# A change to a kernel

A Trainium2 kernel in raw Bass. Each change is traced through the code before it is run; then its result is given, and at the end why.

## The inputs

From the reference program:

~~~python
D_MODEL = 2048
BATCH = 1
SEQ = 512
DEPTH = 1
DEC_BATCH = 8
DEC_SEQ = 1
PAST_LEN = 4096
PAGE_SIZE = 128
D_HG = D_MODEL // 2
D_NSA = D_MODEL - D_HG
HG_DK = 128
HG_DV = 128
HG_HEADS = D_HG // HG_DK
HG_CHUNK = 32
NSA_DH = 64
NSA_HEADS = D_NSA // NSA_DH
NSA_KV_HEADS = 4
NSA_GROUP = NSA_HEADS // NSA_KV_HEADS
KV_DIM = NSA_KV_HEADS * NSA_DH
CMP_L = 32
CMP_D = 16
CMP_R = CMP_L // CMP_D
CMP_HID = 2 * NSA_DH
SLC_L = 64
N_SEL = 16
WINDOW = 512
SLC_QBLK = 16
WIN_QBLK = 128
D_IN = 4 * D_HG + 2 * D_NSA + 6 * KV_DIM + 3 * NSA_HEADS
ALPHA = (2.0 * DEPTH) ** 0.25
BETA = (8.0 * DEPTH) ** -0.25
LN_EPS = 1e-5
RMS_EPS = 1e-6
FORCED_SCORE = 1e4
kernel_name = 'hymba_hgrn2_nsa_decode_step'
_drawn_inputs = setup_inputs
def setup_inputs(seed: int = 0) -> dict:
    key = jax.random.key(seed)
    ks = jax.random.split(key, 16)
    nrm = jax.random.normal
    f32 = jnp.float32
    n_pages = PAST_LEN // PAGE_SIZE
    n_pool = (DEC_BATCH * n_pages * 5) // 4
    win_buf = min(WINDOW, PAST_LEN)
    x_prompt = nrm(ks[0], (BATCH, SEQ, D_MODEL), f32)
    x_sample = nrm(ks[1], (DEC_BATCH, DEC_SEQ, D_MODEL), f32)
    cache_kv = nrm(ks[2], (DEPTH, n_pool, PAGE_SIZE, 4, NSA_KV_HEADS, NSA_DH), f32)
    cache_win = nrm(ks[3], (DEPTH, DEC_BATCH, win_buf, 2, NSA_KV_HEADS, NSA_DH), f32)
    state_hgrn = 0.5 * nrm(ks[4], (DEPTH, DEC_BATCH, HG_HEADS, HG_DK, HG_DV), f32)
    page_table = jax.random.permutation(ks[5], n_pool)[:DEC_BATCH * n_pages].reshape(DEC_BATCH, n_pages).astype(jnp.int32)
    w_in = nrm(ks[6], (DEPTH, D_MODEL, D_IN), f32) * D_MODEL ** -0.5
    hg_lb = nrm(ks[7], (DEPTH + 1, D_HG), f32)
    hg_norm_g = 1.0 + 0.02 * nrm(ks[8], (DEPTH, D_HG), f32)
    cmp_w1 = nrm(ks[9], (DEPTH, 2, CMP_L, NSA_DH, CMP_HID), f32) * (CMP_L * NSA_DH) ** -0.5
    cmp_w2 = nrm(ks[10], (DEPTH, 2, CMP_HID, NSA_DH), f32) * CMP_HID ** -0.5
    cmp_pe = 0.5 * nrm(ks[11], (DEPTH, 2, CMP_L, NSA_DH), f32)
    w_out = nrm(ks[12], (DEPTH, D_MODEL, D_MODEL), f32) * (BETA * D_MODEL ** -0.5)
    ln_g = 1.0 + 0.02 * nrm(ks[13], (DEPTH, D_MODEL), f32)
    ln_b = 0.02 * nrm(ks[14], (DEPTH, D_MODEL), f32)
    return {'x_prompt': x_prompt, 'x_sample': x_sample, 'cache_kv': cache_kv, 'cache_win': cache_win,
            'state_hgrn': state_hgrn, 'page_table': page_table, 'w_in': w_in, 'hg_lb': hg_lb,
            'hg_norm_g': hg_norm_g, 'cmp_w1': cmp_w1, 'cmp_w2': cmp_w2, 'cmp_pe': cmp_pe,
            'w_out': w_out, 'ln_g': ln_g, 'ln_b': ln_b}
def setup_inputs(seed=0):
    import zlib
    import numpy as np
    out = dict(_drawn_inputs(seed))
    spreads = {}
    factors = {'cache_kv': 7.487, 'hg_norm_g': 8.0, 'ln_g': 2.755, 'ln_b': 2.788}
    for name, (base, spread) in spreads.items():
        noise = np.random.default_rng([zlib.crc32(name.encode()), seed]).standard_normal(out[name].shape)
        drawn = base * np.exp(spread * noise) if base else spread * noise
        out[name] = jnp.asarray(drawn.astype(out[name].dtype))
    for name, factor in factors.items():
        out[name] = (out[name] * factor).astype(out[name].dtype)
    return out
~~~

## The kernel

This version passes the check below. Parts that the changes do not touch are left out, as marked.

~~~python
from contextlib import ExitStack
import numpy as np
import concourse.bass as bass
from concourse import mybir
F32 = mybir.dt.float32
I32 = mybir.dt.int32
U32 = mybir.dt.uint32
ALU = mybir.AluOpType
ACT = mybir.ActivationFunctionType
AX_X = mybir.AxisListType.X
P = 128
D = 2048
KT = D // P
SEQ = 512
NB = 8
T = SEQ + NB
TH = T // 2
NQT = SEQ // P
HG = 8
KVH, G, DH = 4, 4, 64
CL, CD = 32, 16
# ... lines 22 to 26 left out
PSUB = SEQ // CD
PCMP = PSUB - 1
NBLK = PAST // SL
WIN = 512
LEVELS = (64, 32, 16, 8, 4, 2, 1)
NLEV = len(LEVELS) + 1
SCALE = DH ** -0.5
# ... lines 34 to 41 left out
C_ID, C_ONE, C_CAUS = 0, 128, 256
# ... lines 43 to 49 left out
C_EPS = C_OWN + 256
# ... lines 51 to 92 left out
    def sem(name):
        made.append(nc.alloc_semaphore(prefix + name))
        return made[-1]
    ctx.callback(release)
    return sem
class Leads:
    def __init__(self, *sems):
        self.sems = sems
    def give(self, eng):
        for s in self.sems:
            eng.sem_inc(s, 1)
    def after(self, eng, s, n):
        eng.wait_ge(s, n + any(s is x for x in self.sems))
def hgrn_phase(nc, io, keep):
    const, masks, oT = keep["const"], keep["masks"], keep["oT"]
    cst = lambda a, n: const[:, a:a + n]
    ident, ones = cst(C_ID, P), cst(C_ONE, P)
    with ExitStack() as ctx:
        sb = lambda name, shape, dt=F32: ctx.enter_context(nc.sbuf_tensor(name, shape, dt))
        ps = lambda name, shape: ctx.enter_context(nc.psum_tensor(name, shape, F32))
        sem = _semaphores(nc, ctx)
# ... lines 114 to 119 left out
        hp = sb("hp", [P, 4])
# ... lines 121 to 125 left out
        X = [sb(f"X{L}", [P, SEQ]) for L in LEVELS]
# ... lines 127 to 137 left out
        x_in, par_in = sem("x_in"), sem("par_in")
# ... lines 139 to 147 left out
        kd_t, kd_e, ds = sem("kd_t"), sem("kd_e"), sem("ds")
# ... lines 149 to 153 left out
        leads = Leads(st, o_e, lnm, fk, fin, at, st_out, new_out)
        after = leads.after
        block = ctx.enter_context(nc.Block())
        @block.gpsimd
        def _(pool):
            leads.give(pool)
        @block.sync
        def _(sp):
# ... lines 162 to 166 left out
            for a in range(4):
                sp.dma_start(xT[:, 4 * a:4 * a + 4], io["xT"][:, 4 * a:4 * a + 4]).then_inc(x_in, 16)
            sp.dma_start(w[1], io["w_in"][1]).then_inc(w_in[1], 16)
            def load(h, js):
                for j in js:
                    after(sp, proj, 4 * h + j - 1)
                    sp.dma_start(w[j % 2], io["w_in"][bass.ds(4 * h + j, 1)]
                                 .rearrange("a p k e -> p (a k) e")).then_inc(w_in[j % 2], 16)
            def states(h, last):
                after(sp, st, 4 * h + 4)
                sp.dma_start(io["hgrn_prompt"][bass.ds(h, 1)].rearrange("a k v -> k (a v)"),
                             St[:, 3, :]).then_inc(st_out, 16)
                after(sp, snew, h + 1)
                sp.dma_start(io["hgrn_sample"][:, bass.ds(h, 1)].rearrange("b a k v -> k (b a) v"),
# ... lines 181 to 183 left out
            def load_state(h):
                sp.dma_start(Sold[:], io["state"][:, bass.ds(h, 1)]
# ... lines 186 to 196 left out
        def _(pe):
# ... lines 198 to 209 left out
            def turn_values(h):
# ... lines 211 to 213 left out
                for c in range(NQT):
                    mm = nc.tensor.transpose(pM[:, c, :], hi[:, c * P:(c + 1) * P], ident)
                mm.then_inc(v_t, 1)
                after(pe, fk, h + 1)
                nc.tensor.transpose(pO[0:NB, 0:P], kT[:, SEQ:T], ident)
                nc.tensor.transpose(pO[0:NB, P:2 * P], hi[:, SEQ:T], ident).then_inc(s_t, 1)
            def turn_decayed(h):
                after(pe, kd_r, h + 1)
                after(pe, v_e, h + 1)
                for c in range(NQT):
                    mm = nc.tensor.transpose(pM[:, c, :], kd[:, c * P:(c + 1) * P], ident)
# ... lines 225 to 231 left out
            def state_terms(h):
# ... lines 233 to 235 left out
                mm.then_inc(ds, 1)
            def levels(h, c):
# ... lines 238 to 243 left out
                cols = slice(c * P, (c + 1) * P)
                for n in range(NLEV):
                    left, right = (X[n], X[n]) if n < 7 else (kT, hq)
                    mm = nc.tensor.matmul(lev[:, n, :], left[:, cols], right[:, cols], start=True, stop=True)
                mm.then_inc(lv, 1)
            def outputs(h):
                after(pe, s_e, h + 1)
                for c in range(NQT):
                    cols = slice(c * P, (c + 1) * P)
# ... lines 253 to 270 left out
            after(pe, x_in, 64)
# ... lines 272 to 301 left out
        def _(act):
            def empty(h, j, free=None):
# ... lines 304 to 306 left out
                nc.scalar.activation(raw[j][:].rearrange("p (a t) -> p a t", a=2), pj[j % 2][:, :, 0:TH],
                                     ACT.Copy).then_inc(evac, 1)
            def first(h):
                after(act, evac, 4 * h + 1)
                after(act, fk, h)
                nc.scalar.activation(en[:], hf[:], ACT.Sigmoid)
                nc.scalar.activation(ep[:], hf[:], ACT.Sigmoid, scale=-1.0).then_inc(exps, 1)
                after(act, evac, 4 * h + 4)
                after(act, fin, h)
                nc.scalar.activation(gg[:], hg[:], ACT.Sigmoid).then_inc(eg, 1)
# ... lines 317 to 321 left out
                for n in range(7):
                    after(act, dlev, 7 * h + n + 1)
                    nc.scalar.activation(X[n][:], X[n][:], ACT.Exp).then_inc(elev, 1)
            def values(h):
                after(act, v_t, h + 1)
                nc.scalar.activation(Vn[:], pM[:], ACT.Copy).then_inc(v_e, 1)
            def decayed(h):
                after(act, kd_t, h + 1)
                nc.scalar.activation(kdn[:], pM[:], ACT.Copy).then_inc(kd_e, 1)
            def norm(h):
                after(act, ms, h + 1)
                nc.scalar.activation(rs[:, 0:SEQ].rearrange("p (a b) -> p a b", a=4), lev[:, 0:4, :], ACT.Ln,
                                     scale=1.0 / P, bias=const[:, C_EPS:C_EPS + 1]).then_inc(lnm, 1)
                nc.scalar.activation(rs[:, SEQ:T], lev[:, 4, 0:NB], ACT.Ln,
                                     scale=1.0 / P, bias=const[:, C_EPS:C_EPS + 1]).then_inc(lnm, 1)
# ... lines 337 to 357 left out
        def _(v):
# ... lines 359 to 375 left out
            def gates(h):
                nc.vector.tensor_copy(hp[:, 0:2].unsqueeze(2), lbx[:, 3:5, bass.ds(h, 1)])
                nc.vector.tensor_copy(hp[:, 2:3], normg[:, bass.ds(h, 1)]).then_inc(hp_ready, 1)
# ... lines 379 to 389 left out
                for n, L in enumerate(LEVELS):
                    a, x = halves(A[:], L), halves(X[n][:], L)
# ... lines 392 to 394 left out
            def decays(h):
# ... lines 396 to 400 left out
                for n, L in enumerate(LEVELS):
                    after(v, elev, 7 * h + n + 1)
                    x = halves(X[n][:], L)
# ... lines 404 to 420 left out
            def prompt_states(h):
                after(v, ds, h + 1)
# ... lines 423 to 436 left out
            def finish(h):
# ... lines 438 to 449 left out
                nc.vector.tensor_tensor(oT[:, bass.ds(h, 1), :].rearrange("p a t -> p (a t)"), osb[:], gg[:],
# ... lines 451 to 459 left out
def projection_phase(nc, io, keep):
    xT, w, hN = keep["xT"], keep["w"], keep["hN"]
    with ExitStack() as ctx:
        sem = _semaphores(nc, ctx)
# ... lines 464 to 467 left out
        leads = Leads(*evac)
        after = leads.after
# ... lines 470 to 472 left out
        def _(pool):
            leads.give(pool)
        def filled(n, i):
            return (hN[:, bass.ds(2 * i + n, 1), :].rearrange("p s (a t) -> p (s a) t", a=2), pj[n][:, :, 0:TH])
        @block.sync
        def _(sp):
            def load(n, i):
                sp.dma_start(w[n], io["w_in"][bass.ds(4 * HG + 2 * i + n, 1)]
# ... lines 481 to 504 left out
        def _(act):
            with act.Fori(0, pairs + 1) as i:
                after(act, proj, 2 * i + 1)
                nc.scalar.activation(*filled(0, i), ACT.Copy).then_inc(evac[0], 1)
# ... lines 509 to 513 left out
class Chain:
    def __init__(self, eng, sem, i, n, plain=None):
        self.eng, self.sem, self.start, self.n, self.k, self.plain = eng, sem, i * n, n, 0, plain
    def __call__(self, instruction, before_plain=False):
        instruction.then_inc(self.sem, 1)
        self.k += 1
        self.eng.wait_ge(self.sem, self.start + self.k)
        if before_plain:
            self.plain(self.eng)
    def end(self):
        assert self.k == self.n, self.k
def rows_phase(nc, io, keep):
    const, hN, NV, gN, gS = (keep[n] for n in ("const", "hN", "NV", "gN", "gS"))
    w1, w2p, w2v, hb = keep["w1"], keep["w2p"], keep["w2v"], keep["hb"]
    kcT, vc = keep["kcT_p"], keep["vc_p"]
    ident = const[:, C_ID:C_ID + P]
    with ExitStack() as ctx:
        sb = lambda name, shape, dt=F32: ctx.enter_context(nc.sbuf_tensor(name, shape, dt))
        ps = lambda name, shape: ctx.enter_context(nc.psum_tensor(name, shape, F32))
        sem = _semaphores(nc, ctx)
        kvn = sb("kv_new", [NB, 6 * KVH * DH])
        pe_in = sb("pe_in", [P, 2, CL // 2])
        XT = keep["xT"][:].rearrange("p k t -> p (k t)")[:, NQT * 1536:NQT * 1536 + 2 * KVH * CD // 2 * PSUB]
        XT = XT.rearrange("p (a h j n) -> p a h j n", a=2, h=KVH, j=CD // 2)
        sg = sb("sg_p", [P, 2, KVH, PCMP])
        hs = sb("hs_p", [P, 2, KVH, PCMP])
# ... lines 540 to 542 left out
        pH = ps("pH", [P, 2, KVH, 32])
# ... lines 544 to 547 left out
        bias, bias_r = sem("bias"), sem("bias_r")
        gsig, gmul, bg_t = sem("gsig"), sem("gmul"), sem("bg_t")
        xc, hid, hsig, hs_r, kct, kv_r = (sem(n) for n in ("xc", "hid", "hsig", "hs_r", "kct", "kv_r"))
# ... lines 551 to 553 left out
        def _(sp):
            sp.dma_start(pe_in[:], io["pe"]).then_inc(par_in, 16)
            sp.dma_start(w1[:], io["w1"]).then_inc(par_in, 16)
# ... lines 557 to 567 left out
        def _(pe):
            for n, (c, g) in enumerate(groups):
                if n >= 2:
                    pe.wait_ge(copied, n - 1)
                cols, m = (slice(c * P, (c + 1) * P), P) if c < NQT else (slice(SEQ, T), NB)
                for s in range(4):
                    mm = nc.tensor.transpose(tb[n % 2][0:m, s * P:(s + 1) * P], hN[:, KV0 + 4 * g + s, cols], ident)
                mm.then_inc(turned, 1)
            for c in range(NQT):
                mm = nc.tensor.transpose(pK[:, c * P:(c + 1) * P], hN[:, BG0, c * P:(c + 1) * P], ident)
            mm.then_inc(bg_t, 1)
            pe.wait_ge(par_in, 48)
            for kind in range(2):
                for n in range(CL // 2):
                    mm = nc.tensor.matmul(pB[:, kind:kind + 1], w1[:, kind, n, :], pe_in[:, kind, n:n + 1],
                                          start=(n == 0), stop=(n == CL // 2 - 1))
            mm.then_inc(bias, 1)
            pe.wait_ge(xc, 4 * KVH)
            for kind in range(2):
                for n in range(CL // 2):
                    r, jp = divmod(n, CD // 2)
                    mm = nc.tensor.matmul(pH[:, kind, :, 0:PCMP], w1[:, kind, n, :],
                                          XT[:, kind, :, jp, r:r + PCMP],
                                          start=(n == 0), stop=(n == CL // 2 - 1))
            mm.then_inc(hid, 1)
            pe.wait_ge(hs_r, 2)
            pe.wait_ge(w2s, 2)
            pe.wait_ge(gated, 1)
            for hp in range(2):
                for par in range(2):
                    nc.tensor.matmul(pK[:, hp * 32:hp * 32 + PCMP], w2p[:, par, :], hs[:, 0, 2 * hp + par, :],
                                     start=(par == 0), stop=(par == 1))
            for h in range(KVH):
                mm = nc.tensor.matmul(pK[0:PCMP, 64 + h * DH:64 + (h + 1) * DH], hs[:, 1, h, :], w2v[:, 1, :],
# ... lines 602 to 604 left out
        def _(act):
            act.wait_ge(bg_t, 1)
            nc.scalar.activation(gN[:].rearrange("p c n -> p (c n)"), pK[:], ACT.Sigmoid).then_inc(gated, 1)
            for n in range(3):
                nc.scalar.activation(gS[0:16, n, :], hN[32 * n:32 * n + 16, BG0, SEQ:T], ACT.Sigmoid)
            for n in range(NG // 2):
                if n:
                    act.wait_ge(gmul, n)
                nc.scalar.activation(gx[:], hN[:, NG0 + 2 * n:NG0 + 2 * n + 2, :], ACT.Sigmoid).then_inc(gsig, 1)
            act.wait_ge(hid, 1)
            act.wait_ge(bias_r, 1)
            for kind in range(2):
                nc.scalar.activation(sg[:, kind], pH[:, kind, :, 0:PCMP], ACT.Sigmoid,
                                     bias=hb[:, kind:kind + 1]).then_inc(hsig, 1)
        @block.gpsimd
        def _(pool):
            for n in range(2 * KVH):
                par = n % 2
                rows = (hN[par * DH:(par + 1) * DH, KV0 + n // 2, 0:SEQ]
                        .rearrange("p (n j a) -> p a j n", j=CD // 2, a=2))
                for a in range(2):
                    nc.gpsimd.tensor_copy(XT[a * DH:(a + 1) * DH, n // KVH, n % KVH], rows[:, a]).then_inc(xc, 1)
# ... lines 627 to 633 left out
        def _(v):
            for n, (c, g) in enumerate(groups):
                v.wait_ge(turned, n + 1)
                dst, m = (NV[:, c, :], P) if c < NQT else (kvn[:], NB)
                nc.vector.tensor_copy(dst[:, g * 512:(g + 1) * 512], tb[n % 2][0:m, :]).then_inc(copied, 1)
            v.wait_ge(bias, 1)
            nc.vector.tensor_copy(hb[:], pB[:, 0:2]).then_inc(bias_r, 1)
# ... lines 641 to 645 left out
            for kind in range(2):
                v.wait_ge(hsig, 2)
                nc.vector.scalar_tensor_tensor(hs[:, kind], pH[:, kind, :, 0:PCMP], hb[:, kind:kind + 1],
                                               sg[:, kind], ALU.add, ALU.mult).then_inc(hs_r, 1)
# ... lines 650 to 655 left out
def prompt_phase(nc, io, keep):
    const, hN, NV, gN, oT = (keep[n] for n in ("const", "hN", "NV", "gN", "oT"))
    kcT, vc = keep["kcT_p"], keep["vc_p"]
    ident = const[:, C_ID:C_ID + P]
    NU = 2 * NQT
    with ExitStack() as ctx:
        sb = lambda name, shape, dt=F32: ctx.enter_context(nc.sbuf_tensor(name, shape, dt))
        ps = lambda name, shape: ctx.enter_context(nc.psum_tensor(name, shape, F32))
        sem = _semaphores(nc, ctx)
# ... lines 665 to 681 left out
        S = {n: sem("p_" + n) for n in names.split()}
        (q_r, k_r, c_s, c_add, c_max, c_sub, c_exp, c_mul, c_sum, c_top, c_rd, ct, ct_e, s_p, m_d, m_x, nm_r, p_e,
         pt, pe_a, pe_v, pv, rd_a, rd_b, a0, a1, a2, on, ot, fin, cn, cn1) = S.values()
        leads = Leads(*S.values())
        after = leads.after
# ... lines 687 to 690 left out
        def _(pool):
            leads.give(pool)
            with pool.Fori(0, 2) as hp:
                after(pool, pv, hp * 4 * NU)
                for n in range(2):
                    nc.gpsimd.tensor_copy(Kf[:, n, :], hN[:, bass.ds(hp + KV0 + 4 * n + 4, 1), 0:SEQ]
                                          .rearrange("p a t -> p (a t)"))
                nc.gpsimd.tensor_copy(kcf[:], kcT[:, bass.ds(hp, 1), :].rearrange("p a t -> p (a t)"))
                with pool.Fori(0, G) as g:
                    i = hp * G + g
                    after(pool, s_p, i * NU)
                    nc.gpsimd.tensor_copy(Q[:], hN[:, bass.ds(i, 1), 0:SEQ].rearrange("p a t -> p (a t)")
                                          ).then_inc(q_r, 1)
        @block.tensor
        def _(pe):
            def scores(i, u):
                par, qt = divmod(u, NQT)
                rows, cols, n = slice(par * DH, (par + 1) * DH), slice(qt * P, (qt + 1) * P), width(u)
                after(pe, p_e, i * NU + max(u - 1, 0))
                for br in range(2):
                    mm = nc.tensor.matmul(pS[u % 2][:, br, 0:n], Q[rows, cols], Kf[rows, br, 0:n],
                                          start=True, stop=True)
                mm.then_inc(s_p, 1)
            def turn(i, u):
# ... lines 715 to 720 left out
                for br in range(2):
                    for c in range(width(u) // P):
                        mm = nc.tensor.transpose(pT[:, br, c, :], Pb[u % 2][:, br, c * P:(c + 1) * P], ident)
                mm.then_inc(pt, 1)
            def values(i, hp, u):
# ... lines 726 to 729 left out
                for br, kind in ((0, 3), (1, 5)):
                    k = width(u) // P
                    for c in range(k):
                        nc.tensor.matmul(pC[:, 256 + DH * br:256 + DH * br + DH], PT[u % 2][:, br, c, :],
                                         NV[:, c, bass.ds(hp * P + (kind * 256 + par * DH), DH)],
                                         start=(c == 0), stop=(c == k - 1))
                nc.tensor.matmul(pC[:, 256 + 2 * DH:256 + 3 * DH], PTc[0:PCMP, u, :],
                                 vc[0:PCMP, bass.ds(hp * P + par * DH, DH)],
                                 start=True, stop=True).then_inc(pv, 1)
            def step(hp, g):
# ... lines 740 to 744 left out
                for u in range(NU):
                    par, qt = divmod(u, NQT)
                    rows, cols = slice(par * DH, (par + 1) * DH), slice(qt * P, (qt + 1) * P)
                    bank = pC if par == 0 else pX[:].rearrange("p q n -> p (q n)")
                    mm = nc.tensor.matmul(bank[:, 32 * qt:32 * qt + PCMP], Q[rows, cols], kcf[rows, :],
# ... lines 750 to 756 left out
                for u in range(NU):
                    par, qt = divmod(u, NQT)
                    mm = nc.tensor.transpose(pT[0:PCMP, par, qt, :], cs[:, par, qt, 0:PCMP], ident)
# ... lines 760 to 768 left out
                for qt in range(NQT):
                    mm = nc.tensor.transpose(pX[:, qt, :], oN[:, qt].rearrange("p a d -> p (a d)"), ident)
# ... lines 771 to 775 left out
        def _(act):
            def exps(i, u):
# ... lines 778 to 781 left out
                for br in range(2):
                    ins = nc.scalar.activation(Pb[u % 2][:, br, 0:n], pS[u % 2][:, br, 0:n], ACT.Exp,
                                               bias=nm[u % 2][:, br:br + 1], scale=SCALE,
                                               accum_out=den[:, u, br:br + 1])
                ins.then_inc(p_e, 1)
            def empty(i, u):
# ... lines 788 to 790 left out
                nc.scalar.activation(PT[u % 2][:, 0, 0:n, :], pT[:, 0, 0:n, :], ACT.Copy).then_inc(pe_a, 1)
# ... lines 792 to 803 left out
        def _(v):
# ... lines 805 to 820 left out
            def compressed_scores(i):
# ... lines 822 to 825 left out
                for par in range(2):
                    ins = nc.vector.tensor_tensor(s[:, par, :, 0:PCMP],
# ... lines 828 to 830 left out
                ins.then_inc(c_add, 1)
# ... lines 832 to 836 left out
            def compressed_weights(i):
                after(v, c_exp, i + 1)
                for par in range(2):
                    ins = nc.vector.tensor_tensor(cs[:, par], cs[:, par], cm, ALU.mult)
                ins.then_inc(c_mul, 1)
# ... lines 842 to 854 left out
            def combine(i, head0, u):
# ... lines 856 to 863 left out
                nc.vector.tensor_tensor(rd[:, 2:3], crd[:, par, qt:qt + 1], gate[:, 0, bass.ds(head, 1)], ALU.mult)
                nc.vector.tensor_tensor(rd[:, 0:2].unsqueeze(2), rd[:, 0:2].unsqueeze(2),
                                        gate[:, 1:3, bass.ds(head, 1)], ALU.mult).then_inc(rd_b, 1)
# ... lines 867 to 878 left out
            def step(hp, g):
# ... lines 880 to 890 left out
                        top(i, u + 2)
                    if u + 1 < NU:
                        empty(i, u + 1)
                    combine(i, 2 * hp * G + g, u)
                after(v, ot, i + 1)
                nc.vector.tensor_tensor(oT[:, bass.ds(i + HG, 1), 0:SEQ].rearrange("p a t -> p (a t)"),
                                        pX[:].rearrange("p q t -> p (q t)"),
                                        hN[:, bass.ds(i + NG0, 1), 0:SEQ].rearrange("p a t -> p (a t)"),
                                        ALU.mult).then_inc(fin, 1)
            with v.Fori(0, 2) as hp:
                with v.Fori(0, G) as g:
                    step(hp, g)
def decode_phase(nc, io, keep):
    const, oT, gS, qS, ngS = (keep[n] for n in ("const", "oT", "gS", "qS", "ngS"))
    w1, w2p, w2v, hb = (keep[n] for n in ("w1", "w2p", "w2v", "hb"))
    R = KVH * G
    NSLC = (NSEL - 1) * SL + 1
# ... lines 908 to 921 stand in the diff
        Kg, Vg = sb("Kg", [P, NT, KVH, DH]), sb("Vg", [P, NT, KVH, DH])
        Wt = sb("Wt", [P, WIN // P, 2 * KVH * DH])
        KgT = sb("KgT", [P, 2, NT * P])
        KwT = KgT[:, :, 0:WIN]
        qbd = sb("qbd", [P, 2, R])
        pg, pw, pn = sb("pg", [R, NT * P]), sb("pw", [R, WIN]), sb("pn", [R, 260])
        pc = pw[:, 0:256]
        PTc, PTg, PTw = sb("PTcd", [P, 2, R]), sb("PTg", [P, NT, R]), sb("PTw", [P, WIN // P, R])
        col = sb("col", [R, 16])
        acc, om = sb("acc", [R, KVH * DH]), sb("om", [R, KVH * DH])
        ohs = sb("ohs", [P, 2, G])
        i4, i16 = sb("i4", [R, NBLK]), sb("i16", [R, NBLK])
        sc, sc2 = sb("sc", [KVH, NBLK]), sb("sc2", [KVH, NBLK])
        top8, idx8 = sb("top8", [KVH, NSEL]), sb("idx8", [KVH, NSEL], U32)
        idxf, base = sb("idxf", [KVH, NSEL]), sb("base", [KVH, NSEL])
        rb = sb("rb", [KVH, NB, NBLK])
        rhs = sb("rhs", [KVH, 2, KVH, NT])
        gi = sb("gi", [P, 2 * KVH * NT], I32)
        pages = sb("pages", [KVH, NB * NPAGE], I32)
        tb = [ps(f"dtb{n}", [P, 512]) for n in range(2)]
        pH = [ps(f"dpH{n}", [P, 512]) for n in range(2)]
        pK, pO = ps("dpK", [P, 512]), ps("dpO", [P, 512])
# ... lines 944 to 951 stand in the diff
        ct, cev = [sem("ct0"), sem("ct1")], [sem("cev0"), sem("cev1")]
        hid, sgm, hs_r = ([sem(f"{n}{b}") for b in range(2)] for n in ("hid", "sgm", "hs"))
        k2, k2_e = sem("k2"), sem("k2_e")
        init, bchain, cchain, rb_r = (sem(n) for n in ("init", "bchain", "cchain", "rb_r"))
        q_r, cs, nm_c, e_c, pn_r, ptc, ptc_e, pv_c, acc_r = (
            sem(n) for n in ("q_r", "cs", "nm_c", "e_c", "pn_r", "ptc", "ptc_e", "pv_c", "acc_r"))
        imp_r, imp, rhs_r, ix, gi_r = (sem(n) for n in ("imp_r", "imp", "rhs_r", "ix", "gi_r"))
# ... lines 959 to 965 stand in the diff
        def plain(eng):
            eng.sem_inc(passed, 1)
        def steps(eng, do, at_c):
            def step(b, first=False, last=False):
                for item in ORDER:
                    if item == "C":
                        if not first:
                            at_c(b - 1)
                    else:
                        do(item, b, last)
            step(0, first=True)
            with eng.Fori(1, NB - 1) as b:
                step(b)
            step(NB - 1, last=True)
            at_c(NB - 1)
        def following(g, b, last):
            return (g + 1, b) if g < 3 else None if last else (0, b + 1)
        @block.sync
        def _(sp):
# ... lines 985 to 1001 stand in the diff
                plain(sp)
                win = lambda a, n: io["win"][bass.ds(b, 1), 1 + 4 * a:1 + 4 * (a + n)].rearrange(
                    "a (p t) e -> p (a t) e", p=n)
                new = lambda a, n: io["new_rows"][bass.ds(b, 1), a:a + n]
                sp.dma_start(Wt[0:112], win(0, 112)).then_inc(w_in, 16)
                sp.dma_start(Wt[112:127], win(112, 15)).then_inc(w_in, 16)
                sp.dma_start(Wt[127:128, 0:3], io["win"][bass.ds(b, 1), 509:512]).then_inc(w_in, 16)
                sp.dma_start(Wt[127:128, 3], new(1024, 512)).then_inc(w_in, 16)
                for t, a in ((Kg, 512), (Vg, 768)):
                    sp.dma_start(t[SL:SL + 1, NT - 1].rearrange("p h d -> p (h d)"), new(a, 256)).then_inc(new_in, 16)
                sp.wait_ge(w_in, 64 * b + 64)
                plain(sp)
                sp.dma_start(io["win_sample"][bass.ds(b, 1)].rearrange("a (p t) e -> p (a t) e", p=P),
                             Wt[:]).then_inc(w_out, 16)
            rows(0)
            with sp.Fori(1, NB) as b:
                rows(b)
                window(b - 1)
            window(NB - 1)
            after(sp, w_out, 16 * NB)
        @block.gpsimd
        def _(pool):
            leads.give(pool)
            table = cache.rearrange("g r (s d) -> (g r s) d", d=DH)
# ... lines 1026 to 1032 stand in the diff
                plain(pool)
                for kind, tile in enumerate((Kg, Vg)):
                    for h in range(KVH):
                        for t in range(NT):
                            n = P if t < NT - 1 else SL
                            a = (kind * KVH + h) * NT + t
                            pool.indirect_dma_start(
                                out=tile[0:n, t, h, :], out_offset=None, in_=table,
                                in_offset=bass.IndirectOffsetOnAxis(ap=gi[0:n, a:a + 1], axis=0),
                            ).then_inc(g_in, 16)
# ... lines 1043 to 1070 stand in the diff
                        mm.then_inc(hid[g % 2], 1)
                    if n % 2 == 0 and then:
                        turn(*then, n // 2)
                if g == 3:
                    for n in range(2):
                        after(pe, ev[n], 16 * b + (16 if last else 20))
            def second(g, b):
# ... lines 1078 to 1084 stand in the diff
                                                  hs[g % 2][:, 2 * hp + par, :], start=(par == 0), stop=(par == 1))
                else:
                    for h in range(KVH):
                        mm = nc.tensor.matmul(pK[:, h * DH:(h + 1) * DH], hs[g % 2][:, h, :], w2v[:, 1, :],
                                              start=True, stop=True)
                mm.then_inc(k2, 1)
            def scores(out, keys, n, a=0):
                for hp in range(2):
                    mm = nc.tensor.matmul(out[0:R, a:a + n], qbd[:, hp, :], keys[:, hp, a:a + n],
                                          start=(hp == 0), stop=(hp == 1))
                return mm
            def chosen(b):
                pe.wait_ge(g_in, 1024 * b + 1024)
                pe.wait_ge(new_in, 32 * b + 32)
                units = [(Kg, hp, tq) for hp in range(2) for tq in range(2)] + [(Wt, hp, 0) for hp in range(2)]
                for u, (src, hp, tq) in enumerate(units):
                    if u >= 2:
                        pe.wait_ge(cev[u % 2], 3 * b + u // 2)
# ... lines 1103 to 1107 left out
                    for j in range(4):
                        t = 4 * tq + j
                        n = SL + 1 if src is Kg and t == NT - 1 else P
                        rows = (Kg[0:n, t, 2 * hp:2 * hp + 2, :].rearrange("p h d -> p (h d)") if src is Kg
                                else Wt[:, t, hp * P:(hp + 1) * P])
                        mm = nc.tensor.transpose(tb[u % 2][:, j * P:j * P + n], rows, ident[0:n, 0:n])
# ... lines 1114 to 1119 left out
                for t in range(NT):
                    n = min(P, NSLC - t * P)
                    mm = nc.tensor.transpose(tb[0][0:n, t * R:(t + 1) * R], pg[:, t * P:t * P + n], ident[0:R, 0:R])
                mm.then_inc(pts, 1)
                pe.wait_ge(pts_e, b + 1)
                after(pe, acc_r, b + 1)
# ... lines 1126 to 1130 left out
                after(pe, e_w, b + 1)
                plain(pe)
                for t in range(WIN // P):
                    mm = nc.tensor.transpose(tb[1][:, t * R:(t + 1) * R], pw[:, t * P:(t + 1) * P], ident[0:R, 0:R])
# ... lines 1135 to 1142 left out
                for hp in range(2):
                    mm = nc.tensor.transpose(tb[0][:, hp * R:(hp + 1) * R], om[:, hp * P:(hp + 1) * P],
                                             ident[0:R, 0:R])
                mm.then_inc(omt, 1)
                after(pe, c_done, b + 1)
            def blocks(b):
                after(pe, k2_e, 4 * b + 4)
# ... lines 1150 to 1153 left out
                for nt in range(2):
                    n = min(P, NCMP - nt * P)
                    mm = nc.tensor.transpose(tb[0][0:n, nt * R:(nt + 1) * R], pn[:, 1 + nt * P:1 + nt * P + n],
                                             ident[0:R, 0:R])
# ... lines 1158 to 1161 left out
                                 start=True, stop=True).then_inc(imp, 1)
                pe.wait_ge(ptc_e, b + 1)
                for nt in range(2):
                    n = min(P, NCMP - nt * P)
                    mm = nc.tensor.matmul(pO[0:R, 0:256], PTc[0:n, nt, :], vc[0:n, nt, :],
                                          start=(nt == 0), stop=(nt == 1))
                mm.then_inc(pv_c, 1)
                pe.wait_ge(rhs_r, b + 1)
                plain(pe)
                for a in range(2):
                    mm = nc.tensor.matmul(pK[:, 128:128 + KVH * NT], const[0:KVH, C_HALF + a * P:C_HALF + (a + 1) * P],
                                          rhs[:, a].rearrange("p h t -> p (h t)"), start=(a == 0), stop=(a == 1))
                mm.then_inc(ix, 1)
                after(pe, gi_r, b + 1)
            def do(item, b, last):
                if item == "B":
                    blocks(b)
                elif item[0] == "H":
# ... lines 1180 to 1192 stand in the diff
                src = tb[n][:].rearrange("p (s q) -> p q s", q=CD // ROWS)
                a = j % 2
                for par in range(2):
                    dst = XT[g % 2][a * DH:(a + 1) * DH, j // 2:CD // 2:2, 2 * hp + par, 0:HSUB]
# ... lines 1197 to 1209 stand in the diff
            for u in range(n, 6, 2):
                dst, hp, tq = units[u]
                eng.wait_ge(ct[n], 3 * b + u // 2 + 1)
                if u >= 4:
                    eng.wait_ge(ss, b + 1)
                m = 512 if u >= 4 or tq == 0 else NSLC - 512
                dst = dst[:, hp, tq * 512:tq * 512 + m]
                if n == 0:
                    nc.vector.tensor_copy(dst, tb[0][:, 0:m]).then_inc(cev[0], 1)
                else:
                    nc.scalar.activation(dst, tb[1][:, 0:m], ACT.Copy).then_inc(cev[1], 1)
        @block.scalar
        def _(act):
            def sigmoid(g, b):
# ... lines 1224 to 1230 stand in the diff
                nc.scalar.activation(pg[:, 0:NSLC], pS[0:R, 0:NSLC], ACT.Exp, bias=col[:, 4:5], scale=SCALE,
                                     accum_out=col[:, 5:6]).then_inc(e_s, 1)
                act.wait_ge(nm_w, b + 1)
                nc.scalar.activation(pw[:], pS[0:R, 0:WIN], ACT.Exp, bias=col[:, 8:9], scale=SCALE,
                                     accum_out=col[:, 9:10]).then_inc(e_w, 1)
            def do(item, b, last):
                if item[0] == "H":
                    g = int(item[1])
                    then = following(g, b, last)
# ... lines 1240 to 1253 stand in the diff
            V = nc.vector
# ... lines 1255 to 1266 stand in the diff
                    V.tensor_copy(vc[:, half, :], pK[:, 0:KVH * DH]).then_inc(k2_e, 1)
            def queries(b):
                for hp in range(2):
                    for par in range(2):
                        rows = slice(par * DH, (par + 1) * DH)
                        a = hp * 2 * G + par * G
                        ins = V.tensor_copy(qbd[rows, hp, a:a + G].unsqueeze(2),
                                            qS[rows, hp * G:(hp + 1) * G, bass.ds(b, 1)])
                ins.then_inc(q_r, 1)
            def chosen(b):
                c = Chain(v, cchain, b, 10)
                empty_chosen(V, b)
                v.wait_ge(ss, b + 1)
                c(V.tensor_reduce(col[:, 3:4], pS[0:R, 0:NSLC], AX_X, ALU.max))
                V.tensor_scalar(col[:, 4:5], col[:, 3:4], -SCALE, None, ALU.mult).then_inc(nm_s, 1)
                v.wait_ge(sw, b + 1)
                c(V.tensor_reduce(col[:, 7:8], pS[0:R, 0:WIN], AX_X, ALU.max))
# ... lines 1284 to 1290 left out
                after(v, e_w, b + 1)
                c(V.reciprocal(col[:, 5:6], col[:, 5:6]))
                c(V.reciprocal(col[:, 9:10], col[:, 9:10]))
                c(V.tensor_tensor(col[:, 5:6], col[:, 5:6], gS[:, 1, bass.ds(b, 1)], ALU.mult))
                c(V.tensor_tensor(col[:, 9:10], col[:, 9:10], gS[:, 2, bass.ds(b, 1)], ALU.mult))
# ... lines 1296 to 1306 left out
                V.tensor_tensor(oT[:, HG:2 * HG, bass.ds(b + SEQ, 1)], ohs[:].rearrange("p a g -> p (a g)").unsqueeze(2),
                                ngS[:, :, bass.ds(b, 1)], ALU.mult).then_inc(c_done, 1)
            def blocks(b):
# ... lines 1310 to 1334 left out
                c(V.tensor_tensor(oh, oh, rb[:, bass.ds(b, 1), :].to_broadcast([KVH, NSEL, NBLK]), ALU.mult))
                c(V.tensor_reduce(base[:], oh, AX_X, ALU.add))
                for a in range(2):
                    half = base[:].rearrange("p (t a) -> p a t", a=2)[:, a:a + 1, :]
                    ins = V.tensor_tensor(rhs[:, a], half.to_broadcast([KVH, KVH, NT]),
                                          const[0:KVH, C_EXP:C_EXP + 32].rearrange("p (h t) -> p h t", t=NT),
                                          ALU.mult)
                ins.then_inc(rhs_r, 1)
                v.wait_ge(pv_c, b + 1)
                V.tensor_scalar(acc[:], pO[0:R, 0:256], gS[:, 0, bass.ds(b, 1)], None, ALU.mult).then_inc(acc_r, 1)
                v.wait_ge(ix, b + 1)
                V.tensor_tensor(gi[:].rearrange("p (a n) -> p a n", a=2),
                                pK[:, 128:128 + KVH * NT].unsqueeze(1).to_broadcast([P, 2, KVH * NT]),
                                const[:, C_ROW:C_ROW + 64].rearrange("p (a n) -> p a n", a=2),
                                ALU.add).then_inc(gi_r, 1)
                c.end()
            def do(item, b, last):
                g = int(item[1]) if len(item) > 1 else None
                if item[0] == "H":
                    then = following(g, b, last)
# ... lines 1355 to 1369 stand in the diff
                                      ALU.mult, ALU.add)
# ... lines 1371 to 1377 stand in the diff
    NC = D // 512
    tiles = [(t * P, P) for t in range(NQT)] + [(SEQ, NB)]
    with ExitStack() as ctx:
        sb = lambda name, shape, dt=F32: ctx.enter_context(nc.sbuf_tensor(name, shape, dt))
        sem = _semaphores(nc, ctx, "o_")
        w = [sb(f"wo{n}", [P, KT, 512]) for n in range(2)]
        z = [sb(f"z{n}", [P, D]) for n in range(len(tiles))]
        gb = sb("gb", [P, 2, D])
        st = sb("stat", [P, len(tiles), 4])
        junk = sb("junk", [P, 512])
        bank = [ctx.enter_context(nc.psum_tensor(f"py{n}", [P, 512], F32)) for n in range(8)]
        w_in = [sem("w_in0"), sem("w_in1")]
        x_in, gb_in, y_out = sem("x_in"), sem("gb_in"), sem("y_out")
        mm_r, add_r = sem("mm"), sem("add")
        s0, s1, s2, s3, s4, s5, s6, s7 = (sem(f"s{n}") for n in range(8))
        nt = len(tiles)
        block = ctx.enter_context(nc.Block())
        @block.sync
        def _(sp):
            def load(c):
                sp.dma_start(w[c % 2][:], io["w_out"][c]).then_inc(w_in[c % 2], 16)
            load(0)
            for n, (t0, m) in enumerate(tiles):
                sp.dma_start(z[n][0:m], io["x"][t0:t0 + m]).then_inc(x_in, 16)
# ... lines 1402 to 1423 left out
        def _(act):
            for n, (t0, m) in enumerate(tiles):
# ... lines 1426 to 1429 left out
                for c in range(NC):
                    ins = nc.scalar.activation(sq[c][0:m, :], z[n][0:m, c * 512:(c + 1) * 512], ACT.Square,
                                               accum_out=st[0:m, n, c:c + 1])
                ins.then_inc(s3, 1)
                act.wait_ge(s4, n + 1)
                nc.scalar.activation(st[0:m, n, 1:2], st[0:m, n, 0:1], ACT.Ln, scale=1.0 / D,
                                     bias=const[0:m, C_EPS + 1:C_EPS + 2]).then_inc(s5, 1)
# ... lines 1437 to 1439 left out
        def _(v):
            v.wait_ge(x_in, 16 * nt)
            v.wait_ge(gb_in, 16)
            V = nc.vector
# ... lines 1444 to 1471 left out
def build(nc, io):
    with ExitStack() as ctx:
        def tile(stack, name, shape):
            keep[name] = stack.enter_context(nc.sbuf_tensor(name, shape, F32))
# ... lines 1476 to 1482 left out
        tile(ctx, "w1", [P, 2, CL // 2, 2 * DH])
        tile(ctx, "w2v", [P, 2, DH])
        tile(ctx, "w2p", [P, 2, P])
        tile(ctx, "hb", [P, 2])
# ... lines 1487 to 1515 left out
def kernel(x_prompt, x_sample, cache_kv, cache_win, state_hgrn, page_table, w_in, hg_lb, hg_norm_g,
           cmp_w1, cmp_w2, cmp_pe, w_out, ln_g, ln_b):
# ... lines 1518 to 1525 left out
    rows = np.concatenate([np.arange(HG * P)] + [HG * P + o for o in own])
    wo = f(w_out)[0][rows].reshape(KT, P, 4, 512).transpose(2, 1, 0, 3)
    arrays = {
# ... lines 1529 to 1536 left out
        "cache": f(cache_kv)[0].reshape(-1, PAGE, 4 * KVH * DH),
        "win": f(cache_win)[0].reshape(NB, WIN, 2 * KVH * DH),
        "pages": f(page_table).reshape(1, NB * NPAGE),
        "w1": f(cmp_w1)[0].reshape(2, CL // 2, 2 * DH, 2 * DH).transpose(2, 0, 1, 3),
        "w2": f(cmp_w2)[0].transpose(1, 0, 2),
        "pe": f(cmp_pe)[0].reshape(2, CL // 2, 2 * DH).transpose(2, 0, 1),
        "w_out": wo,
# ... lines 1544 to 1564 left out
~~~

## The check

Each version is built for the chip and then run in the instruction-level simulator with its race detector on. The run must end, and the outputs must be finite and agree with the reference within bounds. A version can fail by a data race, a semaphore race, a deadlock, NaN or inf, wrong values, a read of memory that it has not written, or a refusal by the build. The simulator fills memory that was never written with NaN and refuses most reads of bytes that still belong to an earlier tile. The race detector takes semaphore waits and drains, with what follows from them, as order. Queue order serves between TensorE's matmuls and transposes, except in the row-tile case below; on another engine it does not order a compute instruction's write after an earlier compute instruction's read, whatever the distance. It also counts as data races, when nothing orders them, two engines on one PSUM bank and 32-partition quadrant, reads included; two matmuls from different row tiles of one tiling mode into one bank and quadrant; and two Pool instructions in which different Q7 cores both read or both write the same 16 partitions, the cores being counted from each operand's start partition. A wait on an engine's compute instruction covers its earlier compute instructions. Most reads of SBUF or PSUM bytes last written under another tensor's name are refused, padding included.

## Change 1, to the kernel above

~~~diff
--- before.py
+++ after.py
@@ -908,14 +908,14 @@
     NT = NSEL // 2
     HSUB, ROWS, NTILE = NSUB // 2, 4, NPAGE // 8
     SPAN = PAGE // ROWS
-    half_of = lambda g: 1 - g % 2
+    half_of = lambda g: 1 - g // 2
     ident = const[:, C_ID:C_ID + P]
     cache = io["cache"]
     with ExitStack() as ctx:
         sb = lambda name, shape, dt=F32: ctx.enter_context(nc.sbuf_tensor(name, shape, dt))
         ps = lambda name, shape: ctx.enter_context(nc.psum_tensor(name, shape, F32))
         sem = _semaphores(nc, ctx, "d_")
-        X = [[sb(f"X{k}{half}", [P, NTILE, ROWS, KVH * DH]) for half in range(2)] for k in range(2)]
+        X = [sb(f"Xp{half}", [P, NTILE, ROWS, 2 * KVH * DH]) for half in range(2)]
         XT = [sb(f"XT{n}", [P, CD // 2, KVH, HSUB + 1]) for n in range(2)]
         hs = [sb(f"hs{n}", [P, KVH, HSUB]) for n in range(2)]
         kcT, vc = sb("kcT", [P, 2, NSUB]), sb("vc", [P, 2, KVH * DH])
@@ -944,8 +944,8 @@
         pS = ps("dpS", [P, 1024])
         oh = pg[0:KVH].rearrange("p (s j) -> p s j", s=NSEL)
         pages_in, passed = sem("pages_in"), sem("passed")
-        x_in = [[sem(f"x_in{k}{half}") for half in range(2)] for k in range(2)]
-        x_free = [[sem(f"x_free{k}{half}") for half in range(2)] for k in range(2)]
+        x_in = [sem(f"x_in{half}") for half in range(2)]
+        x_free = [sem(f"x_free{half}") for half in range(2)]
         edge = [sem("edge0"), sem("edge1")]
         w_in, w_out, new_in, g_in = sem("w_in"), sem("w_out"), sem("new_in"), sem("g_in")
         tr, ev = [sem("tr0"), sem("tr1")], [sem("ev0"), sem("ev1")]
@@ -959,7 +959,7 @@
         ss, nm_s, e_s, sw, nm_w, e_w = (sem(n) for n in ("ss", "nm_s", "e_s", "sw", "nm_w", "e_w"))
         pts, pts_e, ptw, ptw_e, pv_s, pv_w, om_r, omt, c_done = (
             sem(n) for n in ("pts", "pts_e", "ptw", "ptw_e", "pv_s", "pv_w", "om_r", "omt", "c_done"))
-        leads = Leads(*x_free[0], *x_free[1], w_out, c_done, *ev, *hid, *hs_r, k2_e, acc_r, gi_r, e_w)
+        leads = Leads(*x_free, w_out, c_done, *ev, *hid, *hs_r, k2_e, acc_r, gi_r, e_w)
         after = leads.after
         block = ctx.enter_context(nc.Block())
         ORDER = "H0 H1 K0 H2 K1 H3 C K2 K3 B".split()
@@ -985,17 +985,16 @@
             sp.dma_start(pages[:], io["pages"].to_broadcast([KVH, NB * NPAGE])).then_inc(pages_in, 16)
             sp.wait_ge(pages_in, 16)
             def rows(b):
-                for g in range(4):
-                    k, half = g // 2, half_of(g)
-                    after(sp, x_free[k][half], b)
+                for half in (1, 0):
+                    after(sp, x_free[half], b)
                     plain(sp)
                     for n in range(NPAGE // 2):
                         t, a = divmod(n, P // SPAN)
                         page = sp.value_load(pages[0:1, bass.ds(b * NPAGE + (half * (NPAGE // 2) + n), 1)],
                                              min_val=0, max_val=cache.shape[0] - 1)
-                        sp.dma_start(X[k][half][a * SPAN:(a + 1) * SPAN, t],
-                                     cache[bass.ds(page, 1), :, k * KVH * DH:(k + 1) * KVH * DH]
-                                     .rearrange("a (n j) e -> (a n) j e", j=ROWS)).then_inc(x_in[k][half], 16)
+                        sp.dma_start(X[half][a * SPAN:(a + 1) * SPAN, t],
+                                     cache[bass.ds(page, 1), :, 0:2 * KVH * DH]
+                                     .rearrange("a (n j) e -> (a n) j e", j=ROWS)).then_inc(x_in[half], 16)
             def window(b):
                 after(sp, c_done, b)
                 after(sp, w_out, 16 * b)
@@ -1026,7 +1025,8 @@
             nc.gpsimd.memset(qbd[:], 0.0).then_inc(init, 1)
             nc.gpsimd.memset(pn[:], 0.0).then_inc(init, 1)
             nc.gpsimd.memset(sc[:], FORCED).then_inc(init, 1)
-            nc.gpsimd.memset(XT[0][:, :, :, HSUB:HSUB + 1], 0.0).then_inc(init, 1)
+            for n in range(2):
+                nc.gpsimd.memset(XT[n][:, :, :, HSUB:HSUB + 1], 0.0).then_inc(init, 1)
             with pool.Fori(0, NB) as b:
                 after(pool, gi_r, b + 1)
                 after(pool, c_done, b)
@@ -1043,28 +1043,28 @@
         @block.tensor
         def _(pe):
             def turn(g, b, u):
-                k, half = g // 2, half_of(g)
+                k, half = g % 2, half_of(g)
                 hp, j = divmod(u, 4)
                 if u == 0:
-                    pe.wait_ge(x_in[k][half], 256 * b + 256)
+                    pe.wait_ge(x_in[half], 256 * b + 256)
                 after(pe, ev[u % 2], 16 * b + 4 * g + u // 2)
                 for t in range(NTILE):
                     mm = nc.tensor.transpose(tb[u % 2][:, t * P:(t + 1) * P],
-                                             X[k][half][:, t, j, hp * P:(hp + 1) * P], ident)
+                                             X[half][:, t, j, (2 * k + hp) * P:(2 * k + hp + 1) * P], ident)
                 mm.then_inc(tr[u % 2], 1)
-                if u == 7:
+                if u == 7 and k == 1:
                     pe.wait_ge(tr[1], 16 * b + 4 * g + 4)
-                    pe.sem_inc(x_free[k][half], 1)
+                    pe.sem_inc(x_free[half], 1)
             def hidden(g, b, last):
                 for n in range(2):
                     after(pe, ev[n], 16 * b + 4 * g + 4)
-                    if g % 2:
-                        after(pe, edge[n], 2 * b + g // 2 + 1)
+                    if g >= 2:
+                        after(pe, edge[n], 2 * b + g - 1)
                 after(pe, hs_r[g % 2], 2 * b + g // 2)
                 then = following(g, b, last)
                 for n in range(CL // 2):
                     r, jp = divmod(n, CD // 2)
-                    mm = nc.tensor.matmul(pH[g % 2][:], w1[:, g // 2, n, :],
+                    mm = nc.tensor.matmul(pH[g % 2][:], w1[:, g % 2, n, :],
                                           XT[g % 2][:, jp, :, r:r + HSUB],
                                           start=(n == 0), stop=(n == CL // 2 - 1))
                     if n == CL // 2 - 1:
@@ -1078,7 +1078,7 @@
                 after(pe, hs_r[g % 2], 2 * b + g // 2 + 1)
                 after(pe, k2_e, 4 * b + g)
                 after(pe, gi_r, b)
-                if g < 2:
+                if g % 2 == 0:
                     for hp in range(2):
                         for par in range(2):
                             mm = nc.tensor.matmul(pK[:, hp * HSUB:(hp + 1) * HSUB], w2p[:, par, :],
@@ -1180,13 +1180,19 @@
                     hidden(int(item[1]), b, last)
                 else:
                     second(int(item[1]), b)
-            pe.wait_ge(init, 4)
+            pe.wait_ge(init, 5)
             for u in range(8):
                 turn(0, 0, u)
             steps(pe, do, chosen)
         def empty(eng, g, b):
             n = 0 if eng is nc.vector else 1
             after(eng, hid[g % 2], 2 * b + g // 2)
+            if g >= 2:
+                rows = slice(n * DH, (n + 1) * DH)
+                dst, src = XT[g % 2][rows, :, :, HSUB:HSUB + 1], XT[g % 2][rows, :, :, 0:1]
+                ins = nc.vector.tensor_copy(dst, src) if n == 0 else nc.scalar.activation(dst, src, ACT.Copy)
+                ins.then_inc(edge[n], 1)
+                after(eng, edge[n], 2 * b + g - 1)
             for u in range(n, 8, 2):
                 hp, j = divmod(u, 4)
                 eng.wait_ge(tr[n], 16 * b + 4 * g + u // 2 + 1)
@@ -1197,13 +1203,6 @@
                     s = src[par * DH:(par + 1) * DH]
                     ins = nc.vector.tensor_copy(dst, s) if n == 0 else nc.scalar.activation(dst, s, ACT.Copy)
                 ins.then_inc(ev[n], 1)
-        def hand_on(eng, g, b):
-            n = 0 if eng is nc.vector else 1
-            after(eng, ev[n], 16 * b + 4 * g + 4)
-            rows = slice(n * DH, (n + 1) * DH)
-            dst, src = XT[1][rows, :, :, HSUB:HSUB + 1], XT[0][rows, :, :, 0:1]
-            ins = nc.vector.tensor_copy(dst, src) if n == 0 else nc.scalar.activation(dst, src, ACT.Copy)
-            ins.then_inc(edge[n], 1)
         def empty_chosen(eng, b):
             n = 0 if eng is nc.vector else 1
             units = [(KgT, hp, tq) for hp in range(2) for tq in range(2)] + [(KwT, hp, 0) for hp in range(2)]
@@ -1224,7 +1223,7 @@
                 after(act, hid[g % 2], 2 * b + g // 2 + 1)
                 after(act, k2_e, 4 * b + max(g - 1, 0))
                 nc.scalar.activation(hs[g % 2][:].rearrange("p a n -> p (a n)"), pH[g % 2][:],
-                                     ACT.Sigmoid, bias=hb[:, g // 2:g // 2 + 1]).then_inc(sgm[g % 2], 1)
+                                     ACT.Sigmoid, bias=hb[:, g % 2:g % 2 + 1]).then_inc(sgm[g % 2], 1)
             def chosen(b):
                 empty_chosen(nc.scalar, b)
                 act.wait_ge(nm_s, b + 1)
@@ -1240,14 +1239,11 @@
                     if then:
                         empty(nc.scalar, *then)
                     sigmoid(g, b)
-                    if then and g % 2:
-                        hand_on(nc.scalar, *then)
                 elif item == "B":
                     act.wait_ge(nm_c, b + 1)
                     nc.scalar.activation(pc[:, 0:NCMP], pS[0:R, 0:NCMP], ACT.Exp, bias=col[:, 1:2], scale=SCALE,
                                          accum_out=col[:, 2:3]).then_inc(e_c, 1)
             empty(nc.scalar, 0, 0)
-            hand_on(nc.scalar, 0, 0)
             steps(act, do, chosen)
         @block.vector
         def _(v):
@@ -1255,12 +1251,12 @@
             def hidden(g, b):
                 v.wait_ge(sgm[g % 2], 2 * b + g // 2 + 1)
                 V.scalar_tensor_tensor(hs[g % 2][:].rearrange("p a n -> p (a n)"), pH[g % 2][:],
-                                       hb[:, g // 2:g // 2 + 1], hs[g % 2][:].rearrange("p a n -> p (a n)"),
+                                       hb[:, g % 2:g % 2 + 1], hs[g % 2][:].rearrange("p a n -> p (a n)"),
                                        ALU.add, ALU.mult).then_inc(hs_r[g % 2], 1)
             def second(g, b):
                 v.wait_ge(k2, 4 * b + g + 1)
                 half = half_of(g)
-                if g < 2:
+                if g % 2 == 0:
                     V.tensor_copy(kcT[:, :, half * HSUB:(half + 1) * HSUB],
                                   pK[:, 0:2 * HSUB].rearrange("p (a n) -> p a n", a=2)).then_inc(k2_e, 1)
                 else:
@@ -1355,15 +1351,13 @@
                     if then:
                         empty(V, *then)
                     hidden(g, b)
-                    if then and g % 2:
-                        hand_on(V, *then)
                 elif item[0] == "K":
                     second(g, b)
                 else:
                     queries(b)
                     blocks(b)
             v.wait_ge(pages_in, 16)
-            v.wait_ge(init, 4)
+            v.wait_ge(init, 5)
             r3 = rb[:].rearrange("p b (g a) -> p (b g) a", a=2)
             for a in range(2):
                 ins = V.tensor_scalar(r3[:, :, a:a + 1], pages[:].unsqueeze(2), float(PAGE), float(SL * a),
@@ -1371,7 +1365,6 @@
             ins.then_inc(rb_r, 1)
             v.wait_ge(rb_r, 1)
             empty(V, 0, 0)
-            hand_on(V, 0, 0)
             steps(v, do, chosen)
 def output_phase(nc, io, keep):
     const, oT = keep["const"], keep["oT"]
~~~

### Trace

1. Hunks in diff order.
- `half_of` becomes `1 - g // 2`. The four `X` tiles become two `Xp` tiles with 512-wide rows.
- `x_in` and `x_free` shrink from 2x2 to 2, and `Leads` takes `*x_free`.
- SP `rows` loops halves 1, 0 and loads both kinds in one DMA per page.
- Pool memsets column `HSUB` of both `XT` tiles, so `init` rises to 5.
- PE `turn` takes kind `g % 2`, columns `(2k+hp)*P`, and frees only when `k == 1`. `hidden` waits `edge` for `g >= 2` and uses `w1[:, g % 2]`. `second` picks keys by `g % 2 == 0`.
- `empty` gains an edge copy for `g >= 2`, and `hand_on` and its four calls go.
- Bias indices on ACT and V become `g % 2`.

2. Order of work. The old g = 0..3 meant (kind, half) = (0,1), (0,0), (1,1), (1,0). The new order is (0,1), (1,1), (0,0), (1,0). `XT[g % 2]`, `hs[g % 2]` and `pH[g % 2]` are now indexed by kind. `w1`, `hb`, the `w2p`/`w2v` choice and the `turn` columns all use `g % 2`, so no place keeps the old kind rule.

3. Space. The old tiles took 4 x (4·4·256·4 = 16384) = 65536 bytes per partition. The new ones take 2 x 32768 = 65536. No growth.

4. Page loads. NPAGE = 32, so each half has 16 pages, with `divmod(n, 4)` giving t = 0..3 and a = 0..3. The destination is [32, 4, 512] and the source is `0:512` rearranged to [32, 4, 512]. Columns 0:256 are kind 0 and 256:512 kind 1. PE reads `(2k+hp)*P`: k=1, hp=1 gives 384:512. Each half receives 16·16 = 256 per b, matching `256 * b + 256`.

5. Can a tile be overwritten while kind 0 or 1 is unread? `x_free[half]` rises once per b, at u = 7 of g = 1 (half 1) or g = 3 (half 0), after `pe.wait_ge(tr[1], 16 * b + 4 * g + 4)`. For g=1, b=0 that is 8: odd units of g=0 give 4 and those of g=1 give 4. That instruction is the newest transpose, and its wait covers the earlier ones, including all of kind 0. SP at b needs b plus the lead. The next `x_in` increments are gated by it, so both waits on one `x_in` value see only that batch's sixteen DMAs.

6. Deadlock on SP? `rows(b)` half 1 needs turn(1, b-1), issued inside H0(b-1). Half 0 needs turn(3, b-1), inside H2(b-1). PE first needs the new half 1 in H3(b-1), turning (0, b). Both gates precede it. C(b-1) runs `chosen(b-2)`, needing `window(b-2)`, which SP issued before `rows(b)`. That window needs `c_done` b-2, from an earlier C. First trip: `rows(1)` waits only for H0(0) and H2(0). Last trip: `window(NB-1)` needs C(6), run in step 7. No cycle.

7. The `init` count. Lines 1026 to 1032 are fully in the diff: qbd, pn, sc, and now two XT memsets make 5. PE and V wait for 5. ACT does not wait itself; its first write to column `HSUB` is in empty(2, 0), after `hid[0]` reached 1, which follows PE's wait on 5. Its empty(0,0) writes only `0:HSUB`, other bytes.

8. The new edge copy, g=2, b=0. V waits `hid[0]` >= 1 (+1 lead), so hidden(0,0) has completed. It copies `XT[0][0:64, ..., 0]` to column `HSUB`. Who wrote column 0? In `empty`, `a = j % 2` and u has parity n, so V writes rows 0:64 and ACT rows 64:128; each engine copies its own rows. A same-engine read after write on V or ACT needs a semaphore wait or an explicit drain. Is there one? hidden(0) waited `ev[n]` at 4 for both n, and V waited for that hidden's `hid`, so the writes have landed.

9. Overwriting column 0 next. Queue order would not order that write after the copy's read, but `after(eng, edge[n], 2 * b + g - 1)` stands between. Counts: g=2 gives 2b+1 and g=3 gives 2b+2, two per b, and `edge` is not in `Leads`. At b=7, g=3 the target is 16 = 8·2. PE waits for the same numbers in `hidden`, so its read of `HSUB` is ordered for both row halves.

10. Does the copy hit a read of that column? Column `HSUB` of `XT[g % 2]` was last read by hidden(g-2), closed by the `hid` wait. Write after write against the previous batch's edge is ordered through the same chain. The data is right: half 1 of the same kind and batch is g-2, and its column 0 follows half 0's last column.

11. Half 1 at b >= 1 now finds a stale edge in column `HSUB`, not the memset zero. Does it matter? At r=1 that column feeds only output 127, compressed index 255. `NCMP` bounds the exponential, `n = min(P, NCMP - nt * P)` bounds the `vc` rows, and the last overlapping window index is 254. The stale value is finite, and at b=0 both tiles are memset. Line 24's region is not printed, but `PCMP = PSUB - 1` shows the same window arithmetic and the old zero was no valid value either.

12. Progress inside H1: PE issues turn(2, b, u) while multiplying from `XT[1]`. u = 2 needs the first evacuation of g=2, needing `hid[0]` >= 2b+1, given by hidden(0), already issued. V and ACT wait besides for their own edge copy and for `tr[n]` of the unit. H2 with turn(3) needs hidden(1). H3 with turn(0, b+1) needs hidden(2). All are behind in PE order.

13. Results in new order. `vc` is now written at K1 rather than first at K2. Its readers in blocks(b-1) closed with `v.wait_ge(pv_c, b)` on V itself. `kcT` is written at K0 and K2; its earlier readers precede the `pv_c` matmuls on PE. `blocks` starts after `k2_e` 4b+4, so all four quarters are present. C uses neither tile. `hs` reuse: sigmoid(g) waits `k2_e` 4b+g-1, meaning second(g-2) was emptied; unchanged counts still fit. `pK` is guarded by `k2_e` 4b+g and `gi_r` b.

14. Removed waits: `hand_on` waited on `ev[n]` for its own engine. Later writes to those columns are ordered by `hid`, so nothing leaned on it. Fewer `plain(sp)` calls alter `passed`, on which no printed line waits. The copies are SBUF to SBUF at partitions 0 and 64 with the former shapes, legal for V and ACT.

15. Weighing: no fault stands. The riskiest new access is the edge copy reading column 0 just before it is overwritten; `after(eng, edge[n], 2 * b + g - 1)` closes the overwrite and the `hid` wait closes the read. The forecast is a pass, with the omitted lines the residual doubt.

Verdict before the run: it passes the check (chance of passing: 93 in 100).

### Result

The version passed the check. It also gave the right result on a Trainium2 chip.

## Why change 1 passed

A near version failed with a data race:

~~~text
RaceCondition: Single-core race (core 0)
WRITE(XT0) without proper synchronization with prior op READ(XT0) which is DVE instruction #1260, but this WRITE is only synchronized with DVE instructions through #1258.
Prior Instruction I-5453 : DVE TensorCopy wait:S[d_hid0]>=2 out=[dt.float32@XT0_set+128:[[4128, 64], [129, 32]]] in=[dt.float32@XT0_set:[[4128, 64], [129, 32]]]  update:S[d_edge0]++1
Current Instruction I-5455 : DVE TensorCopy wait:S[d_tr0]>=9 out=[dt.float32@XT0_set:[[4128, 64], [1032, 4], [1, 128]]] in=[dt.float32@dtb0_set:[[512, 64], [1, 4], [4, 128]]] 
~~~

From that version to this one:

~~~diff
--- before.py
+++ after.py
@@ -1193,4 +1193,5 @@
                 ins = nc.vector.tensor_copy(dst, src) if n == 0 else nc.scalar.activation(dst, src, ACT.Copy)
                 ins.then_inc(edge[n], 1)
+                after(eng, edge[n], 2 * b + g - 1)
             for u in range(n, 8, 2):
                 hp, j = divmod(u, 4)
~~~

The weakest place is the edge copy in `empty` for `g >= 2`. It reads column 0 of `XT[g % 2]` into column `HSUB`, and the first unit's evacuation then overwrites column 0 on the same engine. On DVE, queue order does not order a write after an earlier read. That rule is stated with the check, and the message applies it. `after(eng, edge[n], 2 * b + g - 1)` makes the engine wait for the copy's own increment before the `u` loop.

The near version lacks only this line. Its message names the pair. I-5453 copies from column 0 to offset +128, after `d_hid0` >= 2 (count 1 plus the lead), and raises `d_edge0`. I-5455 waits only for `d_tr0` >= 9, which is 16·0 + 4·2 + 0 + 1, so g = 2, u = 0. It writes `XT0` from its start, synchronized through DVE #1258 while the read is #1260. ACT's half has the same form; no message shows it.

The copy's own read is safe. `hid[0]` follows `hidden(0)`, which waited for both `ev`, so column 0 has landed. For `g >= 2`, PE reads column `HSUB` only after waiting for the same `edge` counts. Those are 1 and 2 in batch 0 and reach 16 at b = 7, g = 3.

The trace in hindsight. The forecast was right. Step 9 decided it: it placed the risk at the overwrite of column 0 and closed it with the `edge` wait, the very line the near version lacks. Step 11 rested partly on left-out lines, since `NCMP` is not printed, and took 254 as the last window index from the form of `PCMP`. The pass settles that the stale edge value at b >= 1 does not disturb the outputs. It also settles the init count of 5 and, in the simulator and on the chip, the progress argued in steps 6 and 12.

To carry over. When a saved column is copied out of a buffer just before the same DVE or ACT queue refills that buffer, look for a wait on the copy's own semaphore between the copy and the first refill. Queue order does not supply that order under this check.
